# Conformer, attention, MLP and mixer stack with adaptive modulation, one core

A Trainium2 kernel in Tile, and a series of changes to it. Each change is traced through the code, then its result is given.

Activations stay in SBUF with the 1024 features on partitions as eight tiles of 256 positions. Each weight piece that `wpiece` takes is loaded into the `raw` tag and split into high and low halves, and `mm3` adds three products per tile into PSUM banks; the bank tags are `acc`, `mm` and `ms`. After four start pieces, the rest of the modulation vectors `mod1` and `mod2` is computed in 32 pieces listed in `todo`, which `fill` and `step` calls, those inside `conformer`, `mlp` and `attention` first, take one after another; `step` leaves a piece's finish in `pending` until the next `step`. `mlp` walks its hidden layer, four times `D` wide, in eight blocks of 512 columns and calls `fill(b)` once per block. Engines are ordered by the dependencies that the framework derives from tile reads and writes in code order, and a reused tile waits for the release of its slot.

## The inputs

The reference program's inputs, by name, type and shape:

~~~text
x: float32 [1, 256, 1024]
c: float32 [1, 1024]
ada_w: float32 [2, 1024, 6144]
ada_b: float32 [2, 6144]
mix_norm_g: float32 [2, 1024]
mlp_norm_g: float32 [2, 1024]
conv_w_in: float32 [1, 1024, 2048]
conv_b_in: float32 [1, 2048]
conv_dw: float32 [1, 31, 1024]
conv_dw_b: float32 [1, 1024]
conv_ln_g: float32 [1, 1024]
conv_ln_b: float32 [1, 1024]
conv_w_out: float32 [1, 1024, 1024]
conv_b_out: float32 [1, 1024]
attn_w_qkv: float32 [1, 1024, 3072]
attn_q_norm_g: float32 [1, 64]
attn_k_norm_g: float32 [1, 64]
attn_w_o: float32 [1, 1024, 1024]
mlp_w1: float32 [2, 1024, 4096]
mlp_w2: float32 [2, 4096, 1024]
c_2: float32 [1, 1024]
ctx_2: float32 [1, 256, 1024]
c_ctx_2: float32 [1024]
ada_w_2: float32 [2, 1024, 3072]
ada_b_2: float32 [2, 3072]
ln_g_2: float32 [2, 1024]
ln_b_2: float32 [2, 1024]
a_w_in_2: float32 [1, 1024, 6144]
a_ln_g_2: float32 [1, 2048]
a_ln_b_2: float32 [1, 2048]
a_w_s_2: float32 [1, 8, 128, 128]
a_b_s_2: float32 [1, 8, 128]
a_w_out_2: float32 [1, 2048, 1024]
b_w_in_2: float32 [1, 1024, 2560]
b_sink_2: float32 [1, 16]
b_w_out_2: float32 [1, 1024, 1024]
~~~

## The kernel

This version passes the check below. Parts that the changes do not touch are left out, as marked.

~~~python
import math
from contextlib import ExitStack
import numpy as np
import concourse.bass as bass
import concourse.tile as tile
from concourse import mybir
from concourse._compat import with_exitstack
F32 = mybir.dt.float32
R32 = mybir.dt.float32r
AF = mybir.ActivationFunctionType
OP = mybir.AluOpType
AX = mybir.AxisListType
P = 128
S = 256
D = 1024
KT = D // P
H = 16
TAPS = 31
ALPHA = 4.0 ** 0.25
MASKED = -1e30
BOOST = 400
MARKS = []
POOL_TILES = (0, 3, 5)
def constants():
# ... lines 25 to 37 left out
    for p in range(P):
        d = p % 64
        ang = ((row if d < 32 else colp) * inv[d % 16]).astype(np.float32)
        cos[p] = np.cos(ang)
        sin[p] = np.sin(ang) * (1.0 if d % 32 >= 16 else -1.0)
    up = np.where(q[None, :] > q[:, None], np.float32(MASKED), np.float32(0.0))
    lowm = np.where(q[None, :] < q[:, None], np.float32(MASKED), np.float32(0.0))
    return np.ascontiguousarray(
        np.concatenate([ident, blk, neg, cos, sin, up, lowm], axis=1).astype(np.float32))
C_ID, C_BLK, C_NEG, C_COS, C_SIN, C_UP, C_LOW, C_N = 0, 128, 256, 640, 896, 1152, 1280, 1408
@with_exitstack
def stack_kernel(ctx: ExitStack, tc: tile.TileContext, A, consts_in, out):
    nc = tc.nc
    sb = ctx.enter_context(tc.tile_pool(name="sb", bufs=1))
    ps = ctx.enter_context(tc.tile_pool(name="ps", bufs=1, space=bass.MemoryType.PSUM))
    def one(shape, name, dt=F32):
        return sb.tile(shape, dt, name=name, tag=name, bufs=1)
    BUFS = {"raw": 3, "whi": 4, "wlo": 4, "a8": 6, "t4": 6, "t2": 6, "hh": 1, "hl": 1,
            "sm": 16}
    SIZE = {"raw": 2048, "whi": 1024, "wlo": 1024, "a8": 2048, "t4": 1024, "t2": 512,
            "hh": 2048, "hl": 2048, "sm": 16}
    def tmp(tag, name, dt=F32):
        return sb.tile([P, SIZE[tag]], dt, name=name, tag=tag, bufs=BUFS[tag])
    def bank(tag, name):
        return ps.tile([P, 512], F32, name=name, tag=tag, bufs={"acc": 4, "mm": 2, "ms": 2}[tag])
    mark = lambda lab: MARKS.append((nc.get_next_instruction_name(), lab))
    mark("setup")
    cst = one([P, C_NEG], "cst")
    nc.sync.dma_start(cst, consts_in[:, :C_NEG])
    ident = cst[:, C_ID:C_ID + P]
    blk = cst[:, C_BLK:C_BLK + P]
    groups = [
# ... lines 70 to 79 left out
        [("conv_dw_b", A["conv_dw_b"].rearrange("l (n p) -> (l n) p", p=P)),
         ("conv_ln_g", A["conv_ln_g"].rearrange("l (n p) -> (l n) p", p=P)),
         ("conv_ln_b", A["conv_ln_b"].rearrange("l (n p) -> (l n) p", p=P)),
         ("conv_b_out", A["conv_b_out"].rearrange("l (n p) -> (l n) p", p=P)),
         ("ada_b1", A["ada_b"][1].rearrange("(n p) -> n p", p=P)),
         ("a_ln_g", A["a_ln_g_2"].rearrange("l (n p) -> (l n) p", p=P)),
         ("ln_g", A["ln_g_2"].rearrange("l (n p) -> (l n) p", p=P)),
         ("ln_b", A["ln_b_2"].rearrange("l (n p) -> (l n) p", p=P))],
        [("ada_b_2", A["ada_b_2"].rearrange("l (n p) -> (l n) p", p=P))],
    ]
    col = {}
    colt = []
    def load_cols(gi, eng):
        g = groups[gi]
        rt = sb.tile([P, P], F32, name=f"rows{gi}", tag="rows", bufs=6)
        n = 0
        spans = []
        for name, ap in g:
            if name == "qk":
                for r, src in enumerate((A["attn_q_norm_g"], A["attn_k_norm_g"])):
                    for hf in range(2):
                        eng.dma_start(rt[n + r:n + r + 1, hf * 64:hf * 64 + 64], src)
                k = 2
            else:
                k = ap.shape[0]
                eng.dma_start(rt[n:n + k, :], ap)
            spans.append((name, n, k))
            n += k
        return rt, n, spans
    def turn_cols(gi, rt, n, spans):
        pt = bank("ms", "rowsT")
        nc.tensor.transpose(pt[:, :n], rt[:n, :], ident[:n, :n])
        ct = one([P, n], f"cols{gi}")
        nc.vector.tensor_copy(ct, pt[:, :n])
        for name, o, k in spans:
            col[name] = ct[:, o:o + k]
    def dw(j, t):
        r = j * KT + t
        return col["dw0"][:, r:r + 1] if r < P else col["dw1"][:, r - P:r - P + 1]
    turn_cols(0, *load_cols(0, nc.sync))
    cond = one([P, 3 * KT], "cond")
    nc.scalar.activation(cond[:, :KT], col["c"], AF.Silu)
    cond2 = cond[:, KT:].rearrange("p (k c) -> p k c", c=2)
    for r, nm in enumerate(("c_2", "c_ctx_2")):
        nc.scalar.activation(cond2[:, :, r], col[nm], AF.Silu)
    onesD = one([P, P], "onesD")
    nc.vector.memset(onesD, 1.0 / D)
    epsc = {}
    for e in (1e-5, 1e-6):
        epsc[e] = one([P, 1], f"eps{len(epsc)}")
        nc.vector.memset(epsc[e], e)
    one1 = one([P, 1], "one1")
    sel = one([P, 4], "sel", R32)
    nc.vector.tensor_scalar(sel, ident[:, 0:4], 0.0, None, op0=OP.mult)
    nc.vector.tensor_scalar(sel[:, 1:2], ident[:, 0:1], 0.0, 1.0, op0=OP.mult, op1=OP.add)
    nc.vector.memset(one1, 1.0)
    def load_T(src, name):
        xT = (one([P, KT, S], name) if name == "xT"
              else tmp("a8", name).rearrange("p (k s) -> p k s", k=KT))
        rows = tmp("a8", name + "_rows").rearrange("p (a d) -> p a d", a=2)
        nc.scalar.dma_start(rows, src.rearrange("b (a p) d -> p (b a) d", p=P))
        for m in range(0, KT, 2):
            pt = bank("ms", "xT")
            for mm in range(2):
                for a in range(2):
                    nc.tensor.transpose(pt[:, mm * S + a * P:mm * S + (a + 1) * P],
                                        rows[:, a, (m + mm) * P:(m + mm + 1) * P], ident)
            nc.scalar.activation(xT[:, m:m + 2, :].rearrange("p a s -> p (a s)"), pt, AF.Copy)
        return xT
    def raw_piece(ap, a, b, tag="raw"):
        t = tmp(tag, tag).rearrange("p (a b) -> p a b", a=a)
        nc.sync.dma_start(t, ap)
        return t
# ... lines 153 to 171 left out
    boost = [0]
    def wpiece(ap, a, b, pairs=False):
        with tc.high_priority(offset=boost[0]):
            return split_halves(raw_piece(ap, a, b), a, b, pairs)
    def mm3(o, sh, sl, mh, ml, start, stop):
        nc.tensor.matmul(o, sh, mh, start=start, stop=False, skip_group_check=True)
        nc.tensor.matmul(o, sh, ml, start=False, stop=False, skip_group_check=True)
        nc.tensor.matmul(o, sl, mh, start=False, stop=stop, skip_group_check=True)
    def kview(w):
        return w.rearrange("(k p) m -> p k m", p=P)
    def lin_block(wv, c0, hh, hl, nk=KT, tag="mm", pairs=False):
        banks = [bank(tag, "lin") for _ in range(2)]
        for kq in range(nk // 4):
            halves = wpiece(wv[:, kq * 4:(kq + 1) * 4, c0:c0 + 512], 4, 512, pairs)
            for hf, (wh, wl) in enumerate(halves):
                for m in range(4):
                    o = banks[m // 2][:, (m % 2) * S:(m % 2 + 1) * S]
                    for kk in range(2):
                        k = kq * 4 + hf * 2 + kk
                        mm3(o, wh[:, kk, m * P:(m + 1) * P], wl[:, kk, m * P:(m + 1) * P], hh[:, k, :], hl[:, k, :],
                            start=(k == 0 and m % 2 == 0), stop=(k == nk - 1))
        return banks
    def split(dst_h, dst_l, src, hi_engine=None):
        nc.scalar.activation(dst_h, src, AF.Copy)
        nc.vector.tensor_sub(dst_l, src, dst_h.bitcast(F32))
    mod1 = one([P, 2, 6, KT], "mod1")
    mod2 = one([P, 2, 3, KT, 2], "mod2")
    apool = [None]
    def ada_half(wv, lhs, n, c0, dst, bias, eng, big=False):
        pe = eng[0] == "pe"
        if pe:
            pr = bank("ms", "ada_r")
        else:
            acc = [apool[0].tile([P, 512], F32, name="aacc", tag="aacc" + e, bufs=2 if e == "dve" else 1) for e in eng]
        nk = 4 if big else 2
        for kq in range(KT // nk):
            ap = wv[:, kq * nk:(kq + 1) * nk, c0:c0 + 512]
            if big:
                t = raw_piece(ap, nk, 512)
            else:
                t = apool[0].tile([P, nk, 512], F32, name="araw", tag="araw", bufs=2)
                nc.sync.dma_start(t, ap)
            for kk in range(nk):
                k = kq * nk + kk
                if pe:
                    nc.tensor.matmul(pr[:n, :], lhs(k), t[:, kk, :], start=(k == 0), stop=(k == KT - 1))
                    continue
                if True:
                    for i in range(n):
                        c = lhs(k)[:, i:i + 1]
                        if k == 0:
                            (nc.vector if eng[i] == "dve" else nc.gpsimd).tensor_scalar(
                                acc[i], t[:, kk, :], c, 0.0, op0=OP.mult, op1=OP.add)
                        elif eng[i] == "dve":
                            nc.vector.scalar_tensor_tensor(acc[i], t[:, kk, :], c, acc[i], op0=OP.mult, op1=OP.add)
                        else:
                            pj = apool[0].tile([P, 512], F32, name="apj", tag="apj", bufs=1)
                            nc.gpsimd.tensor_scalar(pj, t[:, kk, :], c, 0.0, op0=OP.mult, op1=OP.add)
                            nc.gpsimd.tensor_add(acc[i], acc[i], pj)
        def finish():
            if pe:
                pc = bank("ms", "ada_c")
                r = tmp("t2", "ada_row")
                nc.scalar.activation(r[:n, :], pr[:n, :], AF.Copy)
                for m in range(4):
                    nc.tensor.transpose(pc[:, m * n:(m + 1) * n], r[:n, m * P:(m + 1) * P], ident[:n, :n])
            else:
                pw = bank("ms", "ada_r")
                for i in range(n):
                    ah, al = [tmp("t2", "ah", R32) for _ in range(2)]
                    nc.scalar.activation(ah, acc[i], AF.Copy)
                    (nc.gpsimd if eng[i] == "pool" else nc.vector).tensor_sub(al, acc[i], ah.bitcast(F32))
                    for r, a in enumerate((ah, al)):
                        nc.tensor.matmul(pw[:n, :], sel[:, 1 - i:1 - i + n], a, start=(i + r == 0),
                                         stop=(i == n - 1 and r == 1), skip_group_check=True)
                r = tmp("t2", "ada_row")
                nc.scalar.activation(r[:n, :], pw[:n, :], AF.Copy)
                pc = bank("ms", "ada_c")
                for m in range(4):
                    nc.tensor.transpose(pc[:, m * n:(m + 1) * n], r[:n, m * P:(m + 1) * P], ident[:n, :n])
            nc.vector.tensor_add(dst, pc[:, :4 * n].rearrange("p (m n) -> p m n", n=n), bias)
        return finish
    def ada(l, j, hf, eng, big=False):
        f = j * KT + hf * 4
        return ada_half(kview(A["ada_w"][l]), lambda k: cond[:, k:k + 1], 1, j * D + hf * 512,
                 mod1[:, l, j, hf * 4:hf * 4 + 4].unsqueeze(2),
                 col[f"ada_b{l}"][:, f:f + 4].unsqueeze(2), (eng,), big)
    def ada2(l, j, hf, eng):
        f = j * KT + hf * 4
        return ada_half(kview(A["ada_w_2"][l]), lambda k: cond2[:, k, :], 2, j * D + hf * 512,
                 mod2[:, l, j, hf * 4:hf * 4 + 4, :],
                 col["ada_b_2"][:, l * 3 * KT + f:l * 3 * KT + f + 4].unsqueeze(2).to_broadcast([P, 4, 2]), eng)
    def neg_rstd(pv, eps, n=S, pool=None, dst=None):
        mk = lambda nm: (pool.tile([P, 512], F32, name=nm, tag="hn", bufs=6) if pool else tmp("t2", nm))[:, :n]
        r0 = mk("r0") if dst is None else dst
        nc.scalar.activation(r0, pv, AF.Abs_reciprocal_sqrt, bias=epsc[eps])
        t = mk("rt")
        nc.scalar.activation(t, r0, AF.Square, scale=math.sqrt(0.5))
        nc.vector.scalar_tensor_tensor(t, pv, eps, t, op0=OP.add, op1=OP.mult)
        nc.vector.scalar_tensor_tensor(r0, t, 1.5, r0, op0=OP.subtract, op1=OP.mult)
        return r0
    def mean_sq(x):
        pv = bank("ms", "msq")
        for m in range(0, KT, 2):
            sq = tmp("t2", "sq")
            nc.scalar.activation(sq, x[:, m:m + 2, :].rearrange("p a s -> p (a s)"), AF.Square)
            for mm in range(2):
                nc.tensor.matmul(pv[:, :S], onesD, sq[:, mm * S:(mm + 1) * S],
                                 start=(m + mm == 0), stop=(m + mm == KT - 1))
        return pv[:, :S]
    def center(x, dst):
        pm = bank("ms", "mean")
        for m in range(KT):
            nc.tensor.matmul(pm[:, :S], onesD, x[:, m, :], start=(m == 0), stop=(m == KT - 1))
        for m in range(0, KT, 2):
            nc.vector.tensor_sub(dst[:, m:m + 2, :], x[:, m:m + 2, :],
                                 pm[:, :S].unsqueeze(1).to_broadcast([P, 2, S]))
    def rms_mod(x, g, sc, sh, r=None):
        gs = tmp("sm", "gs")[:, :KT]
        nc.vector.scalar_tensor_tensor(gs, sc, 1.0, g, op0=OP.add, op1=OP.mult)
        nc.vector.tensor_scalar(gs, gs, -1.0, None, op0=OP.mult)
        r = neg_rstd(mean_sq(x), 1e-6) if r is None else r
        hh = tmp("hh", "hh", R32).rearrange("p (k s) -> p k s", k=KT)
        hl = tmp("hl", "hl", R32).rearrange("p (k s) -> p k s", k=KT)
        for m in range(KT):
            xn = tmp("t2", "xn")[:, :S]
            nc.vector.scalar_tensor_tensor(xn, x[:, m, :], gs[:, m:m + 1], r, op0=OP.mult, op1=OP.mult)
            nc.scalar.activation(hh[:, m, :], xn, AF.Identity, bias=sh[:, m:m + 1])
            nc.vector.scalar_tensor_tensor(hl[:, m, :], xn, sh[:, m:m + 1], hh[:, m, :].bitcast(F32),
                                           op0=OP.add, op1=OP.subtract)
        return hh, hl
    def mod_only(x, sc, sh):
        hh = tmp("hh", "hh", R32).rearrange("p (k s) -> p k s", k=KT)
        hl = tmp("hl", "hl", R32).rearrange("p (k s) -> p k s", k=KT)
        s1 = tmp("sm", "s1")[:, :KT]
        nc.vector.tensor_scalar(s1, sc, 1.0, None, op0=OP.add)
        for m in range(KT):
            h = tmp("t2", "h")[:, :S]
            nc.vector.tensor_scalar(h, x[:, m, :], s1[:, m:m + 1], sh[:, m:m + 1], op0=OP.mult, op1=OP.add)
            split(hh[:, m, :], hl[:, m, :], h)
        return hh, hl
    def conformer(x, hh, hl, g1, fill):
        wv = kview(A["conv_w_in"][0])
        cp = ExitStack()
        cpool = cp.enter_context(tc.tile_pool(name="cp", bufs=1))
        conv = tmp("a8", "conv").rearrange("p (k s) -> p k s", k=KT)
        b_in = col["conv_b_in"]
        for t2 in range(KT // 2):
            boost[0] = 0 if t2 == 0 else BOOST
            pair = []
            for side in range(2):
                pb = bank("mm", "glu")
                halves = wpiece(wv[:, :, side * D + t2 * S:side * D + (t2 + 1) * S], KT, S)
                for hf, (wh, wl) in enumerate(halves):
                    for m in range(2):
                        for kk in range(4):
                            k = hf * 4 + kk
                            mm3(pb[:, m * S:(m + 1) * S], wh[:, kk, m * P:(m + 1) * P],
                                wl[:, kk, m * P:(m + 1) * P], hh[:, k, :], hl[:, k, :],
                                start=(k == 0 and m == 0), stop=(k == KT - 1))
                pair.append(pb)
            for m in range(2):
                t = t2 * 2 + m
                sg = tmp("t2", "sg")[:, :S]
                nc.scalar.activation(sg, pair[1][:, m * S:(m + 1) * S], AF.Sigmoid, bias=b_in[:, KT + t:KT + t + 1])
                u = cpool.tile([P, TAPS - 1 + S], F32, name="u", tag="u", bufs=4)
                nc.gpsimd.memset(u[:, :TAPS - 1], 0.0)
                nc.vector.scalar_tensor_tensor(u[:, TAPS - 1:], pair[0][:, m * S:(m + 1) * S], b_in[:, t:t + 1],
                                               sg, op0=OP.add, op1=OP.mult)
                cv = conv[:, t, :]
                if t in POOL_TILES:
                    nc.scalar.activation(cv, u[:, :S], AF.Identity, scale=dw(0, t), bias=col["conv_dw_b"][:, t:t + 1])
                    for j in range(1, TAPS):
                        pj = cpool.tile([P, S], F32, name="pj", tag="pj", bufs=3)
                        nc.scalar.activation(pj, u[:, j:j + S], AF.Copy, scale=dw(j, t))
                        nc.gpsimd.tensor_add(cv, cv, pj)
                    continue
                nc.vector.tensor_scalar(cv, u[:, :S], dw(0, t), col["conv_dw_b"][:, t:t + 1],
                                        op0=OP.mult, op1=OP.add)
                for j in range(1, TAPS):
                    nc.vector.scalar_tensor_tensor(cv, u[:, j:j + S], dw(j, t), cv, op0=OP.mult, op1=OP.add)
        fill(4, "pe")
        cp.close()
        apool[0] = ctx.enter_context(tc.tile_pool(name="ada", bufs=1))
        mark("convln")
        center(conv, conv)
        r = neg_rstd(mean_sq(conv), 1e-6)
        fill(2, "pe")
        h2 = tmp("hh", "h2", R32).rearrange("p (k s) -> p k s", k=KT)
        l2 = tmp("hl", "l2", R32).rearrange("p (k s) -> p k s", k=KT)
        for m in range(KT):
            n = tmp("t2", "n")[:, :S]
            nc.vector.scalar_tensor_tensor(n, conv[:, m, :], ngain["conv_ln_g"][:, m:m + 1], r, op0=OP.mult, op1=OP.mult)
            s = tmp("t2", "s")[:, :S]
            nc.scalar.activation(s, n, AF.Silu, bias=col["conv_ln_b"][:, m:m + 1])
            split(h2[:, m, :], l2[:, m, :], s)
        mark("conv_out")
        out_res(x, kview(A["conv_w_out"][0]), h2, l2, g1, bias=col["conv_b_out"])
    def out_res(x, wv, hh, hl, gate, bias=None):
        for b in range(2):
            banks = lin_block(wv, b * 512, hh, hl, tag="acc")
            for m in range(4):
                f = b * 4 + m
                y = banks[m // 2][:, (m % 2) * S:(m % 2 + 1) * S]
                if bias is not None:
                    yb = tmp("t2", "yb")[:, :S]
                    nc.scalar.activation(yb, y, AF.Identity, bias=bias[:, f:f + 1])
                    y = yb
                nc.vector.scalar_tensor_tensor(x[:, f, :], y, gate[:, f:f + 1], x[:, f, :], op0=OP.mult, op1=OP.add)
    def acc_rows(acc, wv, k0, th, tl, first, last):
        for pc in range(2):
            halves = wpiece(wv[:, k0 + pc * 2:k0 + pc * 2 + 2, :], 2, D)
            for hf, (wh, wl) in enumerate(halves):
                kk = pc * 2 + hf
                for m in range(KT):
                    mm3(acc[m // 2][:, (m % 2) * S:(m % 2 + 1) * S], wh[:, 0, m * P:(m + 1) * P],
                        wl[:, 0, m * P:(m + 1) * P], th[:, kk, :], tl[:, kk, :],
                        start=(first and kk == 0 and m % 2 == 0), stop=(last and kk == 3))
    def mlp(x, l, hh, hl, g2, fill):
        w1 = kview(A["mlp_w1"][l])
        w2 = kview(A["mlp_w2"][l])
# ... lines 393 to 395 left out
        for b in range(nb + 1):
            cur = None
            if b < nb:
# ... lines 399 to 401 left out
                for i in range(2):
                    r = tmp("t2", "relu")
                    nc.scalar.activation(r, banks[i], AF.Relu)
                    nc.scalar.activation(r, r, AF.Square)
                    split(th[:, i * 2:i * 2 + 2, :].rearrange("p a s -> p (a s)"),
                          tl[:, i * 2:i * 2 + 2, :].rearrange("p a s -> p (a s)"), r)
                cur = (th, tl)
            if prev is not None:
                acc_rows(acc, w2, (b - 1) * 4, prev[0], prev[1], first=(b == 1), last=(b == nb))
            prev = cur
            if b < nb:
                fill(b)
        for m in range(KT):
            nc.vector.scalar_tensor_tensor(x[:, m, :], acc[m // 2][:, (m % 2) * S:(m % 2 + 1) * S],
                                           g2[:, m:m + 1], x[:, m, :], op0=OP.mult, op1=OP.add)
    def head_norm(pool, banks, gcol, dh, dl):
        for i in range(2):
            sq = pool.tile([P, 512], F32, name="sqh", tag="hn", bufs=6)
            nc.scalar.activation(sq, banks[i], AF.Square)
            pv = bank("ms", "hsq")
            nc.tensor.matmul(pv, blk, sq, start=True, stop=True)
            r = neg_rstd(pv, 1e-6, 512, pool)
            n = pool.tile([P, 512], F32, name="qn", tag="hn", bufs=6)
            nc.vector.scalar_tensor_tensor(n, banks[i], gcol, r, op0=OP.mult, op1=OP.mult)
            split(dh[:, i * 2:i * 2 + 2, :].rearrange("p a s -> p (a s)"),
                  dl[:, i * 2:i * 2 + 2, :].rearrange("p a s -> p (a s)"), n)
    def values_block(wv, c0, hh, hl, tag="mm"):
        banks = [bank(tag, "val") for _ in range(2)]
        for kq in range(2):
            halves = wpiece(wv[:, kq * 4:(kq + 1) * 4, c0:c0 + 512], 4, 512)
            for hf, (wh, wl) in enumerate(halves):
                for a in range(2):
                    for kk in range(2):
                        k = kq * 4 + hf * 2 + kk
                        mm3(banks[a], hh[:, k, a * P:(a + 1) * P], hl[:, k, a * P:(a + 1) * P],
                            wh[:, kk, :], wl[:, kk, :], start=(k == 0), stop=(k == KT - 1))
        return banks
    def out_all(x, load, oh, ol, gate):
        acc = [bank("acc", f"acco{i}") for i in range(4)]
        for b in range(KT // 2):
            for hf, (wh, wl) in enumerate(load(b)):
                k = b * 2 + hf
                for m in range(KT):
                    mm3(acc[m // 2][:, (m % 2) * S:(m % 2 + 1) * S], wh[:, 0, m * P:(m + 1) * P],
                        wl[:, 0, m * P:(m + 1) * P], oh[:, k, :], ol[:, k, :],
                        start=(k == 0 and m % 2 == 0), stop=(k == KT - 1))
        for m in range(KT):
            nc.vector.scalar_tensor_tensor(x[:, m, :], acc[m // 2][:, (m % 2) * S:(m % 2 + 1) * S],
                                           gate[:, m:m + 1], x[:, m, :], op0=OP.mult, op1=OP.add)
    def attention(x, hh, hl, g1, fill):
        wv = kview(A["attn_w_qkv"][0])
        oh = tmp("a8", "oh", R32).rearrange("p (k s) -> p k s", k=KT)
        ol = tmp("a8", "ol", R32).rearrange("p (k s) -> p k s", k=KT)
        qk = [[tmp("a8", f"qk{g}{r}", R32).rearrange("p (c k s) -> p c k s", c=2, k=4) for r in range(2)]
              for g in range(2)]
        v = [[None, None], [None, None]]
        cp = ExitStack()
        hpool = cp.enter_context(tc.tile_pool(name="hp", bufs=1))
        def proj(g, c):
            if c < 2:
                head_norm(hpool, lin_block(wv, c * D + g * 512, hh, hl, tag="acc"), qg[:, c:c + 1], qk[g][0][:, c], qk[g][1][:, c])
                return
            vb = values_block(wv, 2 * D + g * 512, hh, hl, tag="mm")
            for r in range(2):
                v[g][r] = tmp("t4", f"v{r}", R32).rearrange("p (a s) -> p a s", a=2)
            for a in range(2):
                split(v[g][0][:, a, :], v[g][1][:, a, :], vb[a])
        def pair(g, hp):
            (q, k), (vh, vl) = [[qk[g][r][:, c] for r in range(2)] for c in range(2)], v[g]
            po = bank("mm", "po")
            segs = (slice(0, P), slice(P, 384))
            for e in range(2):
                h = g * 8 + hp * 2 + e
                rs = slice(e * 64, e * 64 + 64)
                slope = 2.0 ** (-8.0 * (h + 1) / H)
                sp = bank("acc", "sp")
                mm3(sp[:, :P], q[0][rs, hp, :P], q[1][rs, hp, :P], k[0][rs, hp, :P], k[1][rs, hp, :P],
                    start=True, stop=True)
                mm3(sp[:, P:P + S], q[0][rs, hp, P:], q[1][rs, hp, P:], k[0][rs, hp, :], k[1][rs, hp, :],
                    start=True, stop=True)
                sc = pool.tile([P, 384], F32, name="sc", tag="sc", bufs=4)
                nc.vector.scalar_tensor_tensor(sc, neg, float(np.float32(slope)), sp[:, :384],
                                               op0=OP.mult, op1=OP.add)
                mx = tmp("sm", "mx")
                for i, seg in enumerate(segs):
                    nc.vector.tensor_reduce(mx[:, i:i + 1], sc[:, seg], axis=AX.X, op=OP.max, negate=True)
                for i, seg in enumerate(segs):
                    nc.scalar.activation(sc[:, seg], sc[:, seg], AF.Exp, bias=mx[:, i:i + 1],
                                         accum_out=mx[:, 2 + i:3 + i])
                nc.vector.reciprocal(mx[:, 4:6], mx[:, 2:4])
                for i, seg in enumerate(segs):
                    nc.scalar.activation(sc[:, seg], sc[:, seg], AF.Copy, scale=mx[:, 4 + i:5 + i])
                pp = bank("ms", "pp")
                for i in range(3):
                    nc.tensor.transpose(pp[:, i * P:(i + 1) * P], sc[:, i * P:(i + 1) * P], ident)
                ph = pool.tile([P, 384], R32, name="ph", tag="ph", bufs=3)
                pl = pool.tile([P, 384], R32, name="pl", tag="pl", bufs=3)
                split(ph, pl, pp[:, :384])
                hs = slice(hp * P, (hp + 1) * P)
                o = po[:, e * S:(e + 1) * S]
                mm3(o, vh[:, 0, hs], vl[:, 0, hs], ph[:, :S], pl[:, :S], start=True, stop=False)
                mm3(o[:, P:], vh[:, 1, hs], vl[:, 1, hs], ph[:, S:], pl[:, S:], start=False, stop=True)
            for e in range(2):
                rs = slice(e * 64, e * 64 + 64)
                split(oh[rs, g * 4 + hp, :], ol[rs, g * 4 + hp, :], po[rs, e * S:(e + 1) * S])
        fill("pool")
        for g in range(2):
            for c in range(3):
                proj(g, c)
                if c == 1:
                    fill("pool")
        cp.close()
        pool = cp.enter_context(tc.tile_pool(name="ap", bufs=1))
        neg = pool.tile([P, 384], F32, name="neg", tag="neg", bufs=1)
        nc.scalar.dma_start(neg, consts_in[:, C_NEG:C_COS])
        mark("heads")
        for g in range(2):
            for hp in range(4):
                pair(g, hp)
            fill(*(("pool",) if g == 0 else ()))
        mark("attn_o")
        out_all(x, lambda b: wpiece(kview(A["attn_w_o"][0])[:, b * 2:b * 2 + 2, :], 2, D), oh, ol, g1)
        cp.close()
    def layer_norm_cols(x, g, b, eps):
        center(x, x)
        r = neg_rstd(mean_sq(x), eps)
        for m in range(KT):
            nc.vector.scalar_tensor_tensor(x[:, m, :], x[:, m, :], g[:, m:m + 1], r, op0=OP.mult, op1=OP.mult)
            nc.scalar.activation(x[:, m, :], x[:, m, :], AF.Identity, bias=b[:, m:m + 1])
    mixc = {}
    def mixer_a_consts():
        wsr = tmp("t4", "wsr")
        wsr3 = wsr.rearrange("p (g q) -> p g q", g=8)
        nc.sync.dma_start(wsr3, A["a_w_s_2"][0].rearrange("g p q -> p g q"))
        wst = tmp("t4", "wst")
        for i in range(2):
            pt = bank("ms", "wsT")
# ... lines 539 to 550 left out
        R = tmp("a8", "Rt").rearrange("p (c s) -> p c s", c=16)
# ... lines 552 to 559 left out
    def mixer_a(x, hh, hl, gate, ln, fill):
# ... lines 561 to 569 left out
        for a in range(2):
            bs = sb.tile([P, 4, 6], F32, name="bns", tag="bns", bufs=2)
# ... lines 572 to 575 left out
        def u_block(b):
            banks = lin_block(wv, b * 512, hh, hl, tag="acc")
            for i in range(2):
                c = (b % 2) * 4 + i * 2
                nc.scalar.activation(tt[b // 2][:, c:c + 2, :].rearrange("p a s -> p (a s)"), banks[i],
                                     AF.Gelu_apprx_tanh)
            fill()
        def normed(hf):
            for a in range(2):
                v = vg[a][:, hf * D:(hf + 1) * D]
                nc.vector.tensor_scalar(v, v, st[a][:, 0:1], st[a][:, 2:3], op0=OP.subtract, op1=OP.mult)
# ... lines 587 to 640 left out
        layer_norm_cols(x, ln[0], ln[1], 1e-5)
    def rope(banks, tabs, scale, dh, dl, n):
        cos, sin = tabs
        for i, b in enumerate(banks):
# ... lines 645 to 677 left out
    def mixer_b(x, mod, ch, cl, gate, ln):
        wv = kview(A["b_w_in_2"][0])
        cp = ExitStack()
        pool = cp.enter_context(tc.tile_pool(name="bp", bufs=1))
        tabs = pool.tile([P, C_N - C_COS], F32, name="tabs", tag="tabs", bufs=1)
        nc.scalar.dma_start(tabs, consts_in[:, C_COS:])
        cs = (tabs[:, :S], tabs[:, S:2 * S])
        msk = pool.tile([P, 2, P], R32, name="msk", tag="msk", bufs=1)
        nc.vector.tensor_copy(msk.rearrange("p a s -> p (a s)"), tabs[:, 2 * S:])
        idr = pool.tile([P, P], R32, name="idr", tag="idr", bufs=1)
        nc.vector.tensor_copy(idr, ident)
        sink = pool.tile([P, H], F32, name="sink", tag="sink", bufs=1)
# ... lines 690 to 725 left out
        def load(b):
            with tc.high_priority(offset=boost[0]):
                rw = tmp("raw", "raw").rearrange("p (a b) -> p a b", a=2)
                i = b % 2 * 2
                for a in range(2):
                    nc.sync.dma_start(rw[a * 64:(a + 1) * 64, :, :], wo[b // 2, a, :, i:i + 2, :])
                return split_halves(rw, 2, D)
# ... lines 733 to 735 left out
    def head_b(kt, t, e, po, q3h, q3l, kxh, kxl, vh, vl, sink, idr, msk):
# ... lines 737 to 757 left out
        nc.vector.tensor_scalar(pr[:, 0, :], pr[:, 0, :], mx[:, 10:11], None, op0=OP.mult)
        nc.scalar.activation(pr[:, 1, :], pr[:, 1, :], AF.Copy, scale=mx[:, 11:12])
        o = po[:, e * S:(e + 1) * S]
        for c in range(2):
            pp = bank("ms", "ppb")
            for j in range(2):
                for i in range(2):
                    nc.tensor.transpose(pp[:, j * S + i * P:j * S + (i + 1) * P],
                                        pr[:, i, c * S + j * P:c * S + (j + 1) * P], ident)
            ph, pl = tmp("t2", "phb", R32), tmp("t2", "plb", R32)
            split(ph, pl, pp)
            for j in range(2):
                a = c * 2 + j
                mm3(o, vh[:, a, kt * P:(kt + 1) * P], vl[:, a, kt * P:(kt + 1) * P],
                    ph[:, j * S:(j + 1) * S], pl[:, j * S:(j + 1) * S], start=(a == 0), stop=(a == 3))
    rows = {gi: load_cols(gi, eng) for gi, eng in ((1, nc.scalar), (2, nc.gpsimd), (3, nc.gpsimd), (5, nc.gpsimd))}
    xT = load_T(A["x"], "xT")
    start = ExitStack()
    apool[0] = start.enter_context(tc.tile_pool(name="start", bufs=1))
    r0 = neg_rstd(mean_sq(xT), 1e-6, dst=apool[0].tile([P, S], F32, name="rx", tag="rx", bufs=1))
    rows[4] = load_cols(4, nc.scalar)
    turn_cols(1, *rows[1])
    mark("ada00")
    for j in (1, 0):
        for hf in range(2):
            ada(0, j, hf, "dve", True)()
    g = lambda nm, l: col[nm][:, l * KT:(l + 1) * KT]
    mark("cols")
    for gi in range(2, 6):
        turn_cols(gi, *rows[gi])
    qg = one([P, 2], "qg")
    nc.vector.tensor_scalar(qg[:, 0:1], col["qk"][:, 0:1], -0.125, None, op0=OP.mult)
    nc.vector.tensor_scalar(qg[:, 1:2], col["qk"][:, 1:2], -1.0, None, op0=OP.mult)
    ngain = {}
    for nm in ("conv_ln_g", "ln_g"):
        ngain[nm] = one([P, col[nm].shape[1]], "n" + nm)
        nc.vector.tensor_scalar(ngain[nm], col[nm], -1.0, None, op0=OP.mult)
    mark("norm0")
    hh, hl = rms_mod(xT, g("mix_norm_g", 0), mod1[:, 0, 1, :], mod1[:, 0, 0, :], r0)
    start.close()
    todo = [(0, j, hf) for j in (2, 3, 4, 5) for hf in range(2)]
    todo += [(1, j, hf) for j in range(6) for hf in range(2)]
    todo += [(l, j, hf) for l in range(2) for j in range(3) for hf in range(2)]
    pending = []
    def fill(n, eng):
        for _ in range(n):
            i = len(todo)
            a = todo.pop(0)
            (ada(*a, eng, True) if i > 12 else ada2(*a, (eng, eng)))()
    def step(eng=None):
        while pending:
            pending.pop()()
        if eng and todo:
            i = len(todo)
            a = todo.pop(0)
            pending.append(ada(*a, eng) if i > 12 else ada2(*a, (eng, "pool")))
    mark("conv")
    conformer(xT, hh, hl, mod1[:, 0, 2, :], fill)
    mark("norm1")
    hh, hl = rms_mod(xT, g("mlp_norm_g", 0), mod1[:, 0, 4, :], mod1[:, 0, 3, :])
    mark("mlp0")
    mlp(xT, 0, hh, hl, mod1[:, 0, 5, :], lambda b: step("dve"))
    step()
    mark("norm2")
    hh, hl = rms_mod(xT, g("mix_norm_g", 1), mod1[:, 1, 1, :], mod1[:, 1, 0, :])
    mark("attn")
    attention(xT, hh, hl, mod1[:, 1, 2, :], step)
    mark("norm3")
    hh, hl = rms_mod(xT, g("mlp_norm_g", 1), mod1[:, 1, 4, :], mod1[:, 1, 3, :])
    mark("mlp1")
    mlp(xT, 1, hh, hl, mod1[:, 1, 5, :], lambda b: step("dve"))
    step()
    def md(l, j, r):
        return mod2[:, l, j, :, r]
    def nofill():
        pass
# ... lines 834 to 865 left out
_INS = ['x', 'c', 'ada_w', 'ada_b', 'mix_norm_g', 'mlp_norm_g', 'conv_w_in', 'conv_b_in', 'conv_dw',
# ... lines 867 to 870 left out
def build(shapes):
    import concourse.bacc as _bacc
    nc = _bacc.Bacc("TRN2", target_bir_lowering=False, num_devices=1)
    aps = {n: nc.dram_tensor(f"in_{n}_dram", shapes[n], F32, kind="ExternalInput").ap() for n in _INS}
    cin = nc.dram_tensor("in_consts_dram", (P, C_N), F32, kind="ExternalInput").ap()
    o = nc.dram_tensor("out_0_dram", (1, S, D), F32, kind="ExternalOutput").ap()
    with tile.TileContext(nc, schedule_with_timeline_sim=True) as tc:
        stack_kernel(tc, aps, cin, o)
    return nc
def kernel(**inputs):
    from concourse.bass_utils import run_bass_kernel_spmd as _run
    arrays = {f"in_{n}_dram": np.ascontiguousarray(inputs[n]) for n in _INS}
    nc = build({n: arrays[f"in_{n}_dram"].shape for n in _INS})
    arrays["in_consts_dram"] = constants()
    r = _run(nc, [arrays], core_ids=[0])
    return r.results[0]["out_0_dram"]
~~~

## The check

Each version is built for the chip and then run in the instruction-level simulator with its race detector on. The run must end, and the outputs must be finite and agree with the reference within bounds. A version can fail by a data race (a PSUM bank conflict among them), a semaphore race, a deadlock, NaN or inf, wrong values, a read of memory that it has not written, or a refusal by the build. The simulator fills memory that was never written with NaN and refuses most reads of bytes that still belong to an earlier tile. Tile gives a tile its slot at its first write; tiles of one tag take their slots in the order in which the code first writes them, while other ready work may be reordered; a deadlock over slots is found when the kernel is built.

## Change 1, to the kernel above

~~~diff
--- before.py
+++ after.py
@@ -52,9 +52,9 @@
     ps = ctx.enter_context(tc.tile_pool(name="ps", bufs=1, space=bass.MemoryType.PSUM))
     def one(shape, name, dt=F32):
         return sb.tile(shape, dt, name=name, tag=name, bufs=1)
-    BUFS = {"raw": 3, "whi": 4, "wlo": 4, "a8": 6, "t4": 6, "t2": 6, "hh": 1, "hl": 1,
+    BUFS = {"raw": 3, "araw": 2, "whi": 4, "wlo": 4, "a8": 6, "t4": 6, "t2": 6, "hh": 1, "hl": 1,
             "sm": 16}
-    SIZE = {"raw": 2048, "whi": 1024, "wlo": 1024, "a8": 2048, "t4": 1024, "t2": 512,
+    SIZE = {"raw": 2048, "araw": 1024, "whi": 1024, "wlo": 1024, "a8": 2048, "t4": 1024, "t2": 512,
             "hh": 2048, "hl": 2048, "sm": 16}
     def tmp(tag, name, dt=F32):
         return sb.tile([P, SIZE[tag]], dt, name=name, tag=tag, bufs=BUFS[tag])
@@ -91,7 +91,7 @@
     colt = []
     def load_cols(gi, eng):
         g = groups[gi]
-        rt = sb.tile([P, P], F32, name=f"rows{gi}", tag="rows", bufs=6)
+        rt = sb.tile([P, P], F32, name=f"rows{gi}", tag="rows", bufs=2)
         n = 0
         spans = []
         for name, ap in g:
@@ -105,8 +105,6 @@
                 eng.dma_start(rt[n:n + k, :], ap)
             spans.append((name, n, k))
             n += k
-        return rt, n, spans
-    def turn_cols(gi, rt, n, spans):
         pt = bank("ms", "rowsT")
         nc.tensor.transpose(pt[:, :n], rt[:n, :], ident[:n, :n])
         ct = one([P, n], f"cols{gi}")
@@ -116,7 +114,7 @@
     def dw(j, t):
         r = j * KT + t
         return col["dw0"][:, r:r + 1] if r < P else col["dw1"][:, r - P:r - P + 1]
-    turn_cols(0, *load_cols(0, nc.sync))
+    load_cols(0, nc.sync)
     cond = one([P, 3 * KT], "cond")
     nc.scalar.activation(cond[:, :KT], col["c"], AF.Silu)
     cond2 = cond[:, KT:].rearrange("p (k c) -> p k c", c=2)
@@ -196,21 +194,15 @@
         nc.vector.tensor_sub(dst_l, src, dst_h.bitcast(F32))
     mod1 = one([P, 2, 6, KT], "mod1")
     mod2 = one([P, 2, 3, KT, 2], "mod2")
-    apool = [None]
     def ada_half(wv, lhs, n, c0, dst, bias, eng, big=False):
         pe = eng[0] == "pe"
         if pe:
             pr = bank("ms", "ada_r")
         else:
-            acc = [apool[0].tile([P, 512], F32, name="aacc", tag="aacc" + e, bufs=2 if e == "dve" else 1) for e in eng]
+            acc = [sb.tile([P, 512], F32, name="aacc", tag="aacc" + e, bufs=2 if e == "dve" else 1) for e in eng]
         nk = 4 if big else 2
         for kq in range(KT // nk):
-            ap = wv[:, kq * nk:(kq + 1) * nk, c0:c0 + 512]
-            if big:
-                t = raw_piece(ap, nk, 512)
-            else:
-                t = apool[0].tile([P, nk, 512], F32, name="araw", tag="araw", bufs=2)
-                nc.sync.dma_start(t, ap)
+            t = raw_piece(wv[:, kq * nk:(kq + 1) * nk, c0:c0 + 512], nk, 512, "raw" if big else "araw")
             for kk in range(nk):
                 k = kq * nk + kk
                 if pe:
@@ -225,7 +217,7 @@
                         elif eng[i] == "dve":
                             nc.vector.scalar_tensor_tensor(acc[i], t[:, kk, :], c, acc[i], op0=OP.mult, op1=OP.add)
                         else:
-                            pj = apool[0].tile([P, 512], F32, name="apj", tag="apj", bufs=1)
+                            pj = sb.tile([P, 512], F32, name="apj", tag="apj", bufs=1)
                             nc.gpsimd.tensor_scalar(pj, t[:, kk, :], c, 0.0, op0=OP.mult, op1=OP.add)
                             nc.gpsimd.tensor_add(acc[i], acc[i], pj)
         def finish():
@@ -290,7 +282,7 @@
         gs = tmp("sm", "gs")[:, :KT]
         nc.vector.scalar_tensor_tensor(gs, sc, 1.0, g, op0=OP.add, op1=OP.mult)
         nc.vector.tensor_scalar(gs, gs, -1.0, None, op0=OP.mult)
-        r = neg_rstd(mean_sq(x), 1e-6) if r is None else r
+        r = neg_rstd(mean_sq(x), 1e-6)
         hh = tmp("hh", "hh", R32).rearrange("p (k s) -> p k s", k=KT)
         hl = tmp("hl", "hl", R32).rearrange("p (k s) -> p k s", k=KT)
         for m in range(KT):
@@ -352,7 +344,6 @@
                     nc.vector.scalar_tensor_tensor(cv, u[:, j:j + S], dw(j, t), cv, op0=OP.mult, op1=OP.add)
         fill(4, "pe")
         cp.close()
-        apool[0] = ctx.enter_context(tc.tile_pool(name="ada", bufs=1))
         mark("convln")
         center(conv, conv)
         r = neg_rstd(mean_sq(conv), 1e-6)
@@ -770,31 +761,15 @@
                 a = c * 2 + j
                 mm3(o, vh[:, a, kt * P:(kt + 1) * P], vl[:, a, kt * P:(kt + 1) * P],
                     ph[:, j * S:(j + 1) * S], pl[:, j * S:(j + 1) * S], start=(a == 0), stop=(a == 3))
-    rows = {gi: load_cols(gi, eng) for gi, eng in ((1, nc.scalar), (2, nc.gpsimd), (3, nc.gpsimd), (5, nc.gpsimd))}
+    load_cols(1, nc.scalar)
     xT = load_T(A["x"], "xT")
-    start = ExitStack()
-    apool[0] = start.enter_context(tc.tile_pool(name="start", bufs=1))
-    r0 = neg_rstd(mean_sq(xT), 1e-6, dst=apool[0].tile([P, S], F32, name="rx", tag="rx", bufs=1))
-    rows[4] = load_cols(4, nc.scalar)
-    turn_cols(1, *rows[1])
     mark("ada00")
     for j in (1, 0):
         for hf in range(2):
             ada(0, j, hf, "dve", True)()
     g = lambda nm, l: col[nm][:, l * KT:(l + 1) * KT]
-    mark("cols")
-    for gi in range(2, 6):
-        turn_cols(gi, *rows[gi])
-    qg = one([P, 2], "qg")
-    nc.vector.tensor_scalar(qg[:, 0:1], col["qk"][:, 0:1], -0.125, None, op0=OP.mult)
-    nc.vector.tensor_scalar(qg[:, 1:2], col["qk"][:, 1:2], -1.0, None, op0=OP.mult)
-    ngain = {}
-    for nm in ("conv_ln_g", "ln_g"):
-        ngain[nm] = one([P, col[nm].shape[1]], "n" + nm)
-        nc.vector.tensor_scalar(ngain[nm], col[nm], -1.0, None, op0=OP.mult)
     mark("norm0")
-    hh, hl = rms_mod(xT, g("mix_norm_g", 0), mod1[:, 0, 1, :], mod1[:, 0, 0, :], r0)
-    start.close()
+    hh, hl = rms_mod(xT, g("mix_norm_g", 0), mod1[:, 0, 1, :], mod1[:, 0, 0, :])
     todo = [(0, j, hf) for j in (2, 3, 4, 5) for hf in range(2)]
     todo += [(1, j, hf) for j in range(6) for hf in range(2)]
     todo += [(l, j, hf) for l in range(2) for j in range(3) for hf in range(2)]
@@ -811,6 +786,16 @@
             i = len(todo)
             a = todo.pop(0)
             pending.append(ada(*a, eng) if i > 12 else ada2(*a, (eng, "pool")))
+    mark("cols")
+    for gi in range(2, 6):
+        load_cols(gi, nc.gpsimd)
+    qg = one([P, 2], "qg")
+    nc.vector.tensor_scalar(qg[:, 0:1], col["qk"][:, 0:1], -0.125, None, op0=OP.mult)
+    nc.vector.tensor_scalar(qg[:, 1:2], col["qk"][:, 1:2], -1.0, None, op0=OP.mult)
+    ngain = {}
+    for nm in ("conv_ln_g", "ln_g"):
+        ngain[nm] = one([P, col[nm].shape[1]], "n" + nm)
+        nc.vector.tensor_scalar(ngain[nm], col[nm], -1.0, None, op0=OP.mult)
     mark("conv")
     conformer(xT, hh, hl, mod1[:, 0, 2, :], fill)
     mark("norm1")
~~~

The change moves the `ada_half` tiles into `sb`, cuts the `rows` tag to two buffers, merges `turn_cols` into `load_cols`, loads groups 2 to 5 after `norm0`, and drops the precomputed `r0`. Two things are to be checked: whether every `col` entry read through `norm0` comes from groups 0 and 1, and whether `sb` with `araw`, `aacc` and `apj` fits beside each later pool.

`cond` reads `c`, `c_2` and `c_ctx_2` straight after `load_cols(0, nc.sync)`. The four start pieces add `col["ada_b0"]`, and in the kernel above they too ran with only groups 0 and 1 turned. `norm0` now reads `mix_norm_g`, 16 columns since `g` slices two layers, before groups 2 to 5 are loaded. `rt` holds 128 rows. `dw` indexes 128 columns of `dw0` and 120 of `dw1`, so neither group has 16 rows left, and the two printed last groups do not name it. The kernel above turns group 1 just before `ada00`, so it can be taken to hold `ada_b0`; the two `dw` groups are then 2 and 3, and `mix_norm_g` comes from group 0 or 1.

Per partition `araw` takes 2 × 4096 bytes, `aaccdve` 2 × 2048, `aaccpool` 2048 and `apj` 2048. That is 16384, the size of the `ada` pool that stayed open to the end, and `rows` gives back 4 × 512. Every pool after `conformer` gains 2048 bytes. Inside `conformer`, `cp` needs 4 × 1152 + 3 × 1024 = 7680, less than the 16896 of `ap`, which fits later.

Verdict: it passes the check.

Result: the version passed the check.

## Change 2, to the kernel above

~~~diff
--- before.py
+++ after.py
@@ -196,13 +196,14 @@
         nc.vector.tensor_sub(dst_l, src, dst_h.bitcast(F32))
     mod1 = one([P, 2, 6, KT], "mod1")
     mod2 = one([P, 2, 3, KT, 2], "mod2")
-    apool = [None]
+    apool = [None, 3]
     def ada_half(wv, lhs, n, c0, dst, bias, eng, big=False):
         pe = eng[0] == "pe"
         if pe:
             pr = bank("ms", "ada_r")
         else:
-            acc = [apool[0].tile([P, 512], F32, name="aacc", tag="aacc" + e, bufs=2 if e == "dve" else 1) for e in eng]
+            acc = [apool[0].tile([P, 512], F32, name="aacc", tag="aacc" + ("dve" if e == "dve" else "pool"),
+                                 bufs=2 if e == "dve" else 1) for e in eng]
         nk = 4 if big else 2
         for kq in range(KT // nk):
             ap = wv[:, kq * nk:(kq + 1) * nk, c0:c0 + 512]
@@ -219,13 +220,18 @@
                 if True:
                     for i in range(n):
                         c = lhs(k)[:, i:i + 1]
-                        if k == 0:
+                        if eng[i] == "act":
+                            pj = acc[i] if k == 0 else apool[0].tile([P, 512], F32, name="apj", tag="apj", bufs=apool[1])
+                            nc.scalar.activation(pj, t[:, kk, :], AF.Copy, scale=c)
+                            if k:
+                                nc.gpsimd.tensor_add(acc[i], acc[i], pj)
+                        elif k == 0:
                             (nc.vector if eng[i] == "dve" else nc.gpsimd).tensor_scalar(
                                 acc[i], t[:, kk, :], c, 0.0, op0=OP.mult, op1=OP.add)
                         elif eng[i] == "dve":
                             nc.vector.scalar_tensor_tensor(acc[i], t[:, kk, :], c, acc[i], op0=OP.mult, op1=OP.add)
                         else:
-                            pj = apool[0].tile([P, 512], F32, name="apj", tag="apj", bufs=1)
+                            pj = apool[0].tile([P, 512], F32, name="apj", tag="apj", bufs=apool[1])
                             nc.gpsimd.tensor_scalar(pj, t[:, kk, :], c, 0.0, op0=OP.mult, op1=OP.add)
                             nc.gpsimd.tensor_add(acc[i], acc[i], pj)
         def finish():
@@ -352,11 +358,10 @@
                     nc.vector.scalar_tensor_tensor(cv, u[:, j:j + S], dw(j, t), cv, op0=OP.mult, op1=OP.add)
         fill(4, "pe")
         cp.close()
-        apool[0] = ctx.enter_context(tc.tile_pool(name="ada", bufs=1))
+        apool[:] = ctx.enter_context(tc.tile_pool(name="ada", bufs=1)), 1
         mark("convln")
         center(conv, conv)
         r = neg_rstd(mean_sq(conv), 1e-6)
-        fill(2, "pe")
         h2 = tmp("hh", "h2", R32).rearrange("p (k s) -> p k s", k=KT)
         l2 = tmp("hl", "l2", R32).rearrange("p (k s) -> p k s", k=KT)
         for m in range(KT):
@@ -365,6 +370,8 @@
             s = tmp("t2", "s")[:, :S]
             nc.scalar.activation(s, n, AF.Silu, bias=col["conv_ln_b"][:, m:m + 1])
             split(h2[:, m, :], l2[:, m, :], s)
+        fill(1, "dve")
+        fill(1, "act")
         mark("conv_out")
         out_res(x, kview(A["conv_w_out"][0]), h2, l2, g1, bias=col["conv_b_out"])
     def out_res(x, wv, hh, hl, gate, bias=None):
@@ -414,14 +421,14 @@
         for m in range(KT):
             nc.vector.scalar_tensor_tensor(x[:, m, :], acc[m // 2][:, (m % 2) * S:(m % 2 + 1) * S],
                                            g2[:, m:m + 1], x[:, m, :], op0=OP.mult, op1=OP.add)
-    def head_norm(pool, banks, gcol, dh, dl):
+    def head_norm(banks, gcol, dh, dl):
         for i in range(2):
-            sq = pool.tile([P, 512], F32, name="sqh", tag="hn", bufs=6)
+            sq = tmp("t2", "sqh")
             nc.scalar.activation(sq, banks[i], AF.Square)
             pv = bank("ms", "hsq")
             nc.tensor.matmul(pv, blk, sq, start=True, stop=True)
-            r = neg_rstd(pv, 1e-6, 512, pool)
-            n = pool.tile([P, 512], F32, name="qn", tag="hn", bufs=6)
+            r = neg_rstd(pv, 1e-6, 512)
+            n = tmp("t2", "qn")
             nc.vector.scalar_tensor_tensor(n, banks[i], gcol, r, op0=OP.mult, op1=OP.mult)
             split(dh[:, i * 2:i * 2 + 2, :].rearrange("p a s -> p (a s)"),
                   dl[:, i * 2:i * 2 + 2, :].rearrange("p a s -> p (a s)"), n)
@@ -456,10 +463,12 @@
               for g in range(2)]
         v = [[None, None], [None, None]]
         cp = ExitStack()
-        hpool = cp.enter_context(tc.tile_pool(name="hp", bufs=1))
+        pool = cp.enter_context(tc.tile_pool(name="ap", bufs=1))
+        neg = pool.tile([P, 384], F32, name="neg", tag="neg", bufs=1)
+        nc.scalar.dma_start(neg, consts_in[:, C_NEG:C_COS])
         def proj(g, c):
             if c < 2:
-                head_norm(hpool, lin_block(wv, c * D + g * 512, hh, hl, tag="acc"), qg[:, c:c + 1], qk[g][0][:, c], qk[g][1][:, c])
+                head_norm(lin_block(wv, c * D + g * 512, hh, hl, tag="acc"), qg[:, c:c + 1], qk[g][0][:, c], qk[g][1][:, c])
                 return
             vb = values_block(wv, 2 * D + g * 512, hh, hl, tag="mm")
             for r in range(2):
@@ -505,20 +514,19 @@
                 rs = slice(e * 64, e * 64 + 64)
                 split(oh[rs, g * 4 + hp, :], ol[rs, g * 4 + hp, :], po[rs, e * S:(e + 1) * S])
         fill("pool")
-        for g in range(2):
-            for c in range(3):
-                proj(g, c)
-                if c == 1:
-                    fill("pool")
-        cp.close()
-        pool = cp.enter_context(tc.tile_pool(name="ap", bufs=1))
-        neg = pool.tile([P, 384], F32, name="neg", tag="neg", bufs=1)
-        nc.scalar.dma_start(neg, consts_in[:, C_NEG:C_COS])
+        for c in range(3):
+            proj(0, c)
+        fill("pool")
         mark("heads")
-        for g in range(2):
-            for hp in range(4):
-                pair(g, hp)
-            fill(*(("pool",) if g == 0 else ()))
+        for c in range(3):
+            pair(0, c)
+            proj(1, c)
+        fill("pool")
+        pair(0, 3)
+        fill("pool")
+        for hp in range(4):
+            pair(1, hp)
+        fill()
         mark("attn_o")
         out_all(x, lambda b: wpiece(kview(A["attn_w_o"][0])[:, b * 2:b * 2 + 2, :], 2, D), oh, ol, g1)
         cp.close()
@@ -780,7 +788,7 @@
     mark("ada00")
     for j in (1, 0):
         for hf in range(2):
-            ada(0, j, hf, "dve", True)()
+            ada(0, j, hf, "act" if (j, hf) == (0, 0) else "dve", True)()
     g = lambda nm, l: col[nm][:, l * KT:(l + 1) * KT]
     mark("cols")
     for gi in range(2, 6):
~~~

The change adds an "act" path to `ada_half`, moves two `conformer` fills later, puts `head_norm` temporaries on `t2`, and interleaves `pair(0, c)` with `proj(1, c)`. Two things are to be checked: whether the six `t2` slots and the `acc` and `mm` banks always free up in the new order, and whether the "act" path builds the same `acc` in `aaccpool`.

`head_norm` writes `sqh`, last read by the `blk` matmul, then `r0` and `rt`, then `qn`, read by `split`. A finish writes `ah`, `al` and `ada_row`; `pair` writes no `t2` tile. Each of these is last read before a sixth later one is first written, so a slot is always free. Among the banks, `proj(1, c)` with `c < 2` takes two `acc` banks and reads them out in `head_norm`; each `sp` ends at the `neg` addition; `po` ends at its splits before `values_block` takes both `mm` banks. While `po` is held, the `sp` and `pp` banks that it needs end without a further `mm` bank, so no two holders wait for each other.

In the "act" branch `pj = acc[i] if k == 0`, so `AF.Copy` with `scale=c` writes the first product into `acc`. For `k` 1 to 7 it writes `apj`, and `nc.gpsimd.tensor_add(acc[i], acc[i], pj)` adds it: eight products. Such pieces finish at once, which frees the one `aaccpool` buffer.

`conformer` still takes six entries, and `attention` still has four `fill("pool")` calls and a bare `fill()`, so each `mod1` slice is written before its read.

Verdict: it passes the check.

Result: the version passed the check.

## Change 3, on top of change 1

~~~diff
--- before.py
+++ after.py
@@ -282,7 +282,7 @@
         gs = tmp("sm", "gs")[:, :KT]
         nc.vector.scalar_tensor_tensor(gs, sc, 1.0, g, op0=OP.add, op1=OP.mult)
         nc.vector.tensor_scalar(gs, gs, -1.0, None, op0=OP.mult)
-        r = neg_rstd(mean_sq(x), 1e-6)
+        r = neg_rstd(mean_sq(x), 1e-6) if r is None else r
         hh = tmp("hh", "hh", R32).rearrange("p (k s) -> p k s", k=KT)
         hl = tmp("hl", "hl", R32).rearrange("p (k s) -> p k s", k=KT)
         for m in range(KT):
@@ -509,7 +509,7 @@
         for g in range(2):
             for hp in range(4):
                 pair(g, hp)
-            fill(*(("pool",) if g == 0 else ()))
+            pass
         mark("attn_o")
         out_all(x, lambda b: wpiece(kview(A["attn_w_o"][0])[:, b * 2:b * 2 + 2, :], 2, D), oh, ol, g1)
         cp.close()
~~~

The change lets `rms_mod` use a passed `r` again and replaces the `fill` call after each head group in `attention` with `pass`. Two things are to be checked: whether both halves of `mod1[:, 1, 4, :]` are written before the `norm3` call of `rms_mod` reads them, and whether the later `step` calls still take every `todo` entry and `pending` finish before its consumer.

`todo` holds (1, 3, 0), (1, 3, 1), (1, 4, 0) and (1, 4, 1) at positions 14 to 17, counted from 0. `conformer` takes six entries and `mlp0` eight, and the `step()` behind it finishes the last, so `attention` begins at position 14. Each `step("pool")` first finishes what is in `pending`, then takes one entry. Three such calls remain: one before the projections and one at `c == 1` for each `g`. They take 14, 15 and 16 and finish only 14 and 15.

At `norm3`, (1, 4, 0) is still in `pending`, its `tensor_add` into `dst` not issued, and (1, 4, 1) is still in `todo`. `rms_mod` opens with `nc.vector.scalar_tensor_tensor(gs, sc, 1.0, g, op0=OP.add, op1=OP.mult)`, where `sc` is `mod1[:, 1, 4, :]`. All eight of its columns are unwritten.

The steps in `mlp1` write both halves, but they follow this read in the code and are ordered behind it. The `r` line is harmless: the printed `rms_mod` calls pass none.

Verdict: it reads memory that it has not written, or goes out of bounds.

Result: the version read memory that it had not written, or went out of bounds.

~~~text
RuntimeError: Attempt to read data for sbuf tensor mod1_87 (id: 15) accessed memory that's uninitialized
~~~

## Change 4, on top of change 2

~~~diff
--- before.py
+++ after.py
@@ -241,6 +241,12 @@
                 nc.scalar.activation(r[:n, :], pr[:n, :], AF.Copy)
                 for m in range(4):
                     nc.tensor.transpose(pc[:, m * n:(m + 1) * n], r[:n, m * P:(m + 1) * P], ident[:n, :n])
+            elif big:
+                pc = bank("ms", "ada_c")
+                for i in range(n):
+                    for m in range(4):
+                        nc.tensor.matmul(pc[:, m * n + i:m * n + i + 1], acc[i][:, m * P:(m + 1) * P], one1,
+                                         start=True, stop=True)
             else:
                 pw = bank("ms", "ada_r")
                 for i in range(n):
@@ -267,8 +273,8 @@
         return ada_half(kview(A["ada_w_2"][l]), lambda k: cond2[:, k, :], 2, j * D + hf * 512,
                  mod2[:, l, j, hf * 4:hf * 4 + 4, :],
                  col["ada_b_2"][:, l * 3 * KT + f:l * 3 * KT + f + 4].unsqueeze(2).to_broadcast([P, 4, 2]), eng)
-    def neg_rstd(pv, eps, n=S, pool=None, dst=None):
-        mk = lambda nm: (pool.tile([P, 512], F32, name=nm, tag="hn", bufs=6) if pool else tmp("t2", nm))[:, :n]
+    def neg_rstd(pv, eps, n=S, dst=None):
+        mk = lambda nm: tmp("t2", nm)[:, :n]
         r0 = mk("r0") if dst is None else dst
         nc.scalar.activation(r0, pv, AF.Abs_reciprocal_sqrt, bias=epsc[eps])
         t = mk("rt")
@@ -514,19 +520,20 @@
                 rs = slice(e * 64, e * 64 + 64)
                 split(oh[rs, g * 4 + hp, :], ol[rs, g * 4 + hp, :], po[rs, e * S:(e + 1) * S])
         fill("pool")
-        for c in range(3):
-            proj(0, c)
-        fill("pool")
+        for g in range(2):
+            for c in range(3):
+                proj(g, c)
+                if c == 1:
+                    fill("pool")
+        cp.close()
+        pool = cp.enter_context(tc.tile_pool(name="ap", bufs=1))
+        neg = pool.tile([P, 384], F32, name="neg", tag="neg", bufs=1)
+        nc.scalar.dma_start(neg, consts_in[:, C_NEG:C_COS])
         mark("heads")
-        for c in range(3):
-            pair(0, c)
-            proj(1, c)
-        fill("pool")
-        pair(0, 3)
-        fill("pool")
-        for hp in range(4):
-            pair(1, hp)
-        fill()
+        for g in range(2):
+            for hp in range(4):
+                pair(g, hp)
+            fill(*(("pool",) if g == 0 else ()))
         mark("attn_o")
         out_all(x, lambda b: wpiece(kview(A["attn_w_o"][0])[:, b * 2:b * 2 + 2, :], 2, D), oh, ol, g1)
         cp.close()
@@ -788,7 +795,7 @@
     mark("ada00")
     for j in (1, 0):
         for hf in range(2):
-            ada(0, j, hf, "act" if (j, hf) == (0, 0) else "dve", True)()
+            ada(0, j, hf, "dve", True)()
     g = lambda nm, l: col[nm][:, l * KT:(l + 1) * KT]
     mark("cols")
     for gi in range(2, 6):
~~~

The change gives big `ada_half` calls other than "pe" ones a matmul finish against `one1`, drops `pool` from `neg_rstd`, returns `attention` to projecting before heads with `ap` closed and reopened, and uses "dve" for all start pieces. Two things are to be checked: whether `pair` reads only `pool` and `neg` from the reopened `ap`, and whether each `pc` column holds the partition sum `dst` needs.

`pair` names `pool` for `sc`, `ph` and `pl`, and `neg` for the score addition. Its other operands, `qk`, `v`, `oh`, `ol`, `mx` and `ident`, come from `sb`, its banks from `ps`. `pool` and `neg` are locals of `attention`, looked up when `pair` runs, and both are bound again before `mark("heads")`. The projections use `head_norm`, whose temporaries are `t2`. So the first `ap` holds only a `neg` that nobody reads, and the second `neg` gets its own load of 384 columns before any head.

The Trainium skill's TensorE page gives a matmul as `lhsT.T @ rhs`. With `n` = 1, column `m` of `pc` at partition q is the sum over 128 partitions of `acc[0][:, m * P + q]` times `one1`, which is memset to 1.0. That is feature `m * P + q`, the place the row transpose gave it. Each column is one `start=True, stop=True` matmul, so nothing is added to it later.

Four `fill("pool")` calls and a closing `fill()` still run before `norm3`.

Verdict: it passes the check.

Result: the version passed the check.

## Change 5, on top of change 2

~~~diff
--- before.py
+++ after.py
@@ -241,6 +241,12 @@
                 nc.scalar.activation(r[:n, :], pr[:n, :], AF.Copy)
                 for m in range(4):
                     nc.tensor.transpose(pc[:, m * n:(m + 1) * n], r[:n, m * P:(m + 1) * P], ident[:n, :n])
+            elif big:
+                pc = bank("ms", "ada_c")
+                for i in range(n):
+                    for m in range(4):
+                        nc.tensor.matmul(pc[:, m * n + i:m * n + i + 1], acc[i][:, m * P:(m + 1) * P], one1,
+                                         start=True, stop=True)
             else:
                 pw = bank("ms", "ada_r")
                 for i in range(n):
@@ -267,8 +273,8 @@
         return ada_half(kview(A["ada_w_2"][l]), lambda k: cond2[:, k, :], 2, j * D + hf * 512,
                  mod2[:, l, j, hf * 4:hf * 4 + 4, :],
                  col["ada_b_2"][:, l * 3 * KT + f:l * 3 * KT + f + 4].unsqueeze(2).to_broadcast([P, 4, 2]), eng)
-    def neg_rstd(pv, eps, n=S, pool=None, dst=None):
-        mk = lambda nm: (pool.tile([P, 512], F32, name=nm, tag="hn", bufs=6) if pool else tmp("t2", nm))[:, :n]
+    def neg_rstd(pv, eps, n=S, dst=None):
+        mk = lambda nm: tmp("t2", nm)[:, :n]
         r0 = mk("r0") if dst is None else dst
         nc.scalar.activation(r0, pv, AF.Abs_reciprocal_sqrt, bias=epsc[eps])
         t = mk("rt")
~~~

The change makes big non-"pe" `ada_half` calls finish with fp32 matmuls of `acc` against `one1` straight into `pc`, and removes the `pool` parameter of `neg_rstd`. Two things are to be checked: whether the separate `start=True` matmuls leave every earlier `pc` column intact with the full partition sum, and whether every `neg_rstd` caller fits the new signature.

With `big`, `n` is 1, since only `ada` passes it on. Four matmuls write columns 0 to 3 of `pc`, one each, with `start=True, stop=True`. The Trainium skill's PSUM page says that such a start clears the `has_written` bits of the whole 2 KiB bank, not its data, and overwrites only its own output. No `start=False` matmul writes this `pc`, so the cleared bits are never consulted for it and columns 0 to 2 survive the last start. Each contracts 128 partitions of `acc[i][:, m * P:(m + 1) * P]` with `one1`, memset to 1.0, so row q of column `m` is the full sum for feature `m * P + q`. `nc.vector.tensor_add(dst, ...)` reads exactly these four columns.

`rms_mod`, `conformer` and `layer_norm_cols` call `neg_rstd` with two positional arguments. `head_norm` passes `512` third, which is still `n`. The call for `rx` gives `dst` by keyword. None of these names `pool`, and without one `mk` already took its tiles from `t2`.

Verdict: it passes the check.

Result: the version passed the check.
